# A change to a kernel

A Trainium2 kernel in raw Bass. Each change is traced through the code before it is run; then its result is given, and at the end why.

## The inputs

From the reference program:

~~~python
D_MODEL = 1024
BATCH = 1
SEQ = 2048
DEPTH = 1
CHUNK = 64
RMS_EPS = 1e-6
GDN_HEADS = 8
GDN_DK = 128
GDN_DV = 128
GDN_CONV = 4
SWA_HEADS = 16
SWA_KV_HEADS = 2
SWA_HEAD_DIM = 64
SWA_WINDOW = 128
SWA_BAND_CHUNKS = SWA_WINDOW // CHUNK
REL_BUCKETS = 32
REL_MAX_DIST = 128
GDN_QK_W = GDN_HEADS * GDN_DK
GDN_V_W = GDN_HEADS * GDN_DV
GDN_CONV_CH = 2 * GDN_QK_W + GDN_V_W
SWA_Q_W = SWA_HEADS * SWA_HEAD_DIM
SWA_KV_W = SWA_KV_HEADS * SWA_HEAD_DIM
IN_SPLITS = (GDN_QK_W, GDN_QK_W, GDN_V_W, GDN_HEADS, GDN_HEADS, GDN_V_W,
             SWA_Q_W, SWA_KV_W, SWA_KV_W, SWA_Q_W, D_MODEL, D_MODEL)
D_IN = sum(IN_SPLITS)
SPLIT_POINTS = tuple(int(v) for v in np.cumsum(IN_SPLITS)[:-1])
kernel_name = "hybrid_gdn_swa_sink_gated_merge"
_drawn_inputs = setup_inputs
def setup_inputs(seed: int = 0) -> dict:
    key = jax.random.key(seed)
    ks = jax.random.split(key, 14)
    f32 = jnp.float32
    nrm = jax.random.normal
    x = nrm(ks[0], (BATCH, SEQ, D_MODEL), f32)
    norm_w = 1.0 + 0.02 * nrm(ks[1], (DEPTH, D_MODEL), f32)
    w_in = nrm(ks[2], (DEPTH, D_MODEL, D_IN), f32) * D_MODEL ** -0.5
    conv_w = nrm(ks[3], (DEPTH, GDN_CONV, GDN_CONV_CH), f32) * GDN_CONV ** -0.5
    a_log = jnp.log(jax.random.uniform(ks[4], (DEPTH, GDN_HEADS), f32, minval=1.0, maxval=16.0))
    dt = jnp.exp(jax.random.uniform(ks[5], (DEPTH, GDN_HEADS), f32,
                                    minval=math.log(1e-3), maxval=math.log(1e-1)))
    dt_bias = dt + jnp.log(-jnp.expm1(-dt))
    gdn_norm_w = 1.0 + 0.02 * nrm(ks[6], (DEPTH, GDN_DV), f32)
    attn_sinks = nrm(ks[7], (DEPTH, SWA_HEADS), f32)
    w_o_a = nrm(ks[8], (DEPTH, GDN_V_W, D_MODEL), f32) * GDN_V_W ** -0.5
    w_o_b = nrm(ks[9], (DEPTH, SWA_Q_W, D_MODEL), f32) * SWA_Q_W ** -0.5
    w_out = nrm(ks[10], (DEPTH, D_MODEL, D_MODEL), f32) * D_MODEL ** -0.5
    rel_bias = 0.5 * nrm(ks[11], (REL_BUCKETS, SWA_HEADS), f32)
    final_norm_w = 1.0 + 0.02 * nrm(ks[12], (D_MODEL,), f32)
    return {"x": x, "norm_w": norm_w, "w_in": w_in, "conv_w": conv_w, "a_log": a_log,
            "dt_bias": dt_bias, "gdn_norm_w": gdn_norm_w, "attn_sinks": attn_sinks,
            "w_o_a": w_o_a, "w_o_b": w_o_b, "w_out": w_out, "rel_bias": rel_bias,
            "final_norm_w": final_norm_w}
def setup_inputs(seed=0):
    import zlib
    import numpy as np
    out = dict(_drawn_inputs(seed))
    spreads = {}
    factors = {'norm_w': 4.999, 'gdn_norm_w': 8.0, 'attn_sinks': 8.0, 'final_norm_w': 2.887}
    for name, (base, spread) in spreads.items():
        noise = np.random.default_rng([zlib.crc32(name.encode()), seed]).standard_normal(out[name].shape)
        drawn = base * np.exp(spread * noise) if base else spread * noise
        out[name] = __import__('jax').numpy.asarray(drawn.astype(out[name].dtype))
    for name, factor in factors.items():
        out[name] = (out[name] * factor).astype(out[name].dtype)
    return out
~~~

## The kernel

This version passes the check below. Parts that the changes do not touch are left out, as marked.

~~~python
from contextlib import ExitStack
import numpy as np
import concourse.bass as bass
from concourse import mybir
P = 128
D = 1024
KT = D // P
SEQ = 2048
TB = 512
NB = SEQ // TB
NT = TB // P
H = 8
CH = 64
NC = TB // CH
DH = 64
CONV = 4
TILE = KT * P
EPS = 1e-6
NEG = -3.0e38
BL = 32
LEVELS = 4
HEAD_TILES = 6
# ... lines 23 to 35 left out
def tile_uses():
    uses = [("pro", 0, i) for i in range(PRO_TILES)]
    for b in range(NB):
# ... lines 39 to 42 left out
        if b + 1 < NB:
# ... lines 44 to 47 left out
USE = {use: n for n, use in enumerate(USES)}
WEIGHTS = list(dict.fromkeys((kind, i) for kind, _, i in USES))
WEIGHT = [WEIGHTS.index((kind, i)) for kind, _, i in USES]
TILES = len(WEIGHTS)
FRESH = [WEIGHT.index(f) == n for n, f in enumerate(WEIGHT)]
# ... lines 53 to 65 left out
def state_steps(n1, t):
    return (n1 - 1) * NT + t + 1 - max(0, n1 - 1 - (NB - 1) * H)
def powers(n1, l):
    return (n1 - 1) * (LEVELS + 1) + l
# ... lines 70 to 76 stand in the diff
    def __init__(self, eng, sem, base):
        self.eng, self.sem, self.base, self.k = eng, sem, base, 0
    def inc(self, ins):
        self.k += 1
        ins.then_inc(self.sem, 1)
    def sync(self):
        self.eng.wait_ge(self.sem, self.base + self.k)
    def link(self, ins):
        self.inc(ins)
        self.sync()
def build_program(nc, x, x_turned, w_tiles, w_ba, norm_w, gdn_norm_w, decay_bias, step_const, bias, final_w, masks, saved, sum_rows, out):
    with ExitStack() as ctx:
        def sb(name, shape, dt=F32):
            return ctx.enter_context(nc.sbuf_tensor(name, shape, dt))
        def sem(name, n=None):
            if n is None:
                return ctx.enter_context(nc.semaphore(name))
            return [ctx.enter_context(nc.semaphore(f"{name}{i}")) for i in range(n)]
# ... lines 95 to 105 left out
        kb = sb("kb", [P, CH + TB])
        vb = sb("vb", [P, CH + TB])
        vwin = sb("vwin", [P, NC, P])
        zraw = sb("zraw", [P, 3, CONV - 1 + TB])
        hist = sb("hist", [P, H, 3, CONV - 1])
# ... lines 111 to 113 left out
        qpl = sb("qpl", [P, NT, CH])
# ... lines 115 to 120 left out
        stacked = sb("stacked", [P, BL])
        sums_t = sb("sums_t", [NT * H, P])
        sums_at = sb("sums_at", [P, 2, NT, H])
# ... lines 124 to 130 stand in the diff
        nea = sb("nea", [P, H])
        ba = sb("ba", [P, NT, 2 * H])
        pa = sb("pa", [P, 6, NT, H])
# ... lines 134 to 151 left out
        mx = sb("mx", [P, NT])
        nmx = sb("nmx", [P, NT])
        psum_row = sb("psum_row", [P, NT])
        esink = sb("esink", [P, NT])
# ... lines 156 to 164 left out
        HALVES = ((0, CH), (CH, P))
        BLOCKS = tuple(slice(r, r + BL) for r in range(0, P, BL))
        CORNERS = ((BLOCKS[0], BLOCKS[1]), (BLOCKS[2], BLOCKS[3]))
        def blocks(ap):
            return ap.rearrange("p (t c) -> p t c", t=NT)
        z_sb = blocks(area2[:, 4 * TB:4 * TB + NT * CH])
        inner = blocks(area2[:, 4 * TB + NT * CH:5 * TB])
        yt, vt = inner[:, :, 0:BL], inner[:, :, BL:2 * BL]
        ptt = chunks(scratch(5))
        f_blk, u_blk, fu_blk, p_blk = ptt[:, :, 0:BL], ptt[:, :, BL:2 * BL], ptt[:, :, 0:2 * BL], ptt[:, :, 2 * BL:3 * BL]
        od = blocks(area2[:, 6 * TB:6 * TB + NT * CH])
        t11 = blocks(area2[:, 6 * TB + NT * CH:7 * TB])
        tt = chunks(scratch(8))
# ... lines 178 to 183 left out
        lg = dec_n
        pts = chunks(scratch(2))
# ... lines 186 to 200 left out
        bank = [ctx.enter_context(nc.psum_tensor(f"bank{i}", [P, TB], F32)) for i in range(6)]
        last_banks = ctx.enter_context(nc.psum_tensor("last_banks", [P, 2, TB], F32))
        bank += [last_banks[:, i, :] for i in range(2)]
        def bch(i):
            return bank[i][:, :].rearrange("p (t c) -> p t c", t=NT)
        def pv(b):
            return b[:, 0:NT * CH].rearrange("p (t c) -> p t c", t=NT)
# ... lines 208 to 247 left out
        step_in = sem("step_in")
# ... lines 249 to 275 left out
        merge_product = sem("merge_product")
        merge_act = sem("merge_act")
        merge_dve = sem("merge_dve")
# ... lines 279 to 283 left out
        qs_done = sem("qs_done")
# ... lines 285 to 293 left out
        qo_ready = sem("qo_ready")
        rqo_ready = sem("rqo_ready")
        on_ready = sem("on_ready")
# ... lines 297 to 302 stand in the diff
        pts_ready = sem("pts_ready", 2)
        pv_done = sem("pv_done", 2)
        pv_read = sem("pv_read", 2)
# ... lines 306 to 320 left out
        row_mean = sem("row_mean")
        row_rstd = sem("row_rstd")
        row_final = sem("row_final")
# ... lines 324 to 330 stand in the diff
        block = ctx.enter_context(nc.Block())
        @block.sync
        def _(sp):
# ... lines 334 to 341 left out
            for n in range(len(USES)):
# ... lines 343 to 348 left out
                else:
                    if FRESH[n - SLOTS]:
                        sp.wait_ge(w_saved[s], 16 * saves(n - SLOTS))
                    first = WEIGHT.index(f)
                    sp.wait_ge(w_saved[first % SLOTS], 16 * saves(first))
                    sp.wait_ge(tile_done, n - SLOTS + 1)
                    sp.dma_start(w_sl[:, s, :, :].rearrange("p a n -> p (a n)").bitcast(F32), saved[f]).then_inc(w_in[s], 16)
            for t in range(NT):
                sp.wait_ge(row_half, t + 1)
                sp.wait_ge(row_final, t + 1)
                sp.dma_start(out[NB - 1][:, t, :], y_out[:, t, :]).then_inc(y_stored, 16)
            sp.wait_ge(y_stored, (NB - 1 + NT) * 16)
        @block.gpsimd
        def _(pool):
            pool.memset(kb[:, :], 0.0).then_inc(zeroed, 1)
# ... lines 364 to 382 left out
            def decays(h, n1):
# ... lines 384 to 386 left out
                pool.tensor_tensor(exponent[:, :, :].rearrange("p t (a c) -> p t a c", a=2),
                                   sums_row[:, :, :].rearrange("p t (a c) -> p t a c", a=2),
                                   sums_at[:, :, :, h, None].rearrange("p a t o -> p t a o").to_broadcast([P, NT, 2, CH]),
                                   ALU.subtract).then_inc(row_read, 1)
                pool.wait_ge(row_read, n1)
                pool.tensor_tensor(exponent[:, :, :], exponent[:, :, :], mk[:, MASKED:MASKED + 1, :].to_broadcast([P, NT, P]),
                                   ALU.add).then_inc(gup_ready, 1)
            def head(h, n1, last):
# ... lines 395 to 399 left out
                if not last:
                    pool.wait_ge(nmx_ready[1], n1)
# ... lines 402 to 431 left out
        def _(act):
# ... lines 433 to 443 left out
            def high_part(n):
# ... lines 445 to 448 left out
                act.activation(w_sl[:, s, 0, :], w_raw[:, f % 2, :], ACT.Copy).then_inc(hi_ready, 1)
# ... lines 450 to 464 left out
            def rstd_rows(j):
                act.wait_ge(bc_done, j + 1)
                act.activation(rstd_x, bank[7][:, :], ACT.Copy).then_inc(bc_ready, 1)
            def h_high(j, k):
# ... lines 469 to 471 left out
                act.activation(hT_hi[:, k, :], h32[k % 2], ACT.Copy).then_inc(h_hi, 1)
# ... lines 473 to 482 left out
            act.activation(nea[:, :], db[:, 0, :], ACT.Exp).then_inc(const_ready, 1)
            act.dma_start(fw[:, :], final_w).then_inc(fw_in, 16)
            def prologue(b):
                n = USE["pro", b, 0]
                b1 = b + 1
                ch = Chain(act, act_pro, b * ACT_PRO)
                act.wait_ge(ba_product, b1)
                act.activation(ba_t, bank[7][:, :], ACT.Copy).then_inc(ba_copied, 1)
                yield
                after(act, ot_done, b * H)
                ch.inc(act.activation(kb[:, 0:CH], kb[:, TB:TB + CH], ACT.Copy))
                ch.link(act.activation(vb[:, 0:CH], vb[:, TB:TB + CH], ACT.Copy))
                product(n)
                act.activation(kb[:, CH:CH + TB], bank[bank_of(n)][:, :], ACT.Copy).then_inc(z_read[bank_of(n)], 1)
# ... lines 497 to 499 left out
                ch.inc(act.activation(pa[:, 2, :, :], ba[:, :, 0:H], ACT.Exp, scale=-1.0))
                act.activation(pa[:, 3, :, :], pa[:, 1, :, :], ACT.Exp).then_inc(exps, 1)
                product(n + 1)
                act.activation(vb[:, CH:CH + TB], bank[bank_of(n + 1)][:, :], ACT.Copy).then_inc(z_read[bank_of(n + 1)], 1)
# ... lines 504 to 507 left out
                for v, bk in enumerate((7, 6)):
                    act.wait_ge(vwin_t, b * 2 + v + 1)
                    act.activation(vwin[:, v * NT:(v + 1) * NT, :], bch(bk), ACT.Copy).then_inc(vwin_ready, 1)
                yield
                act.wait_ge(cums, 2 * b + 1)
                act.activation(sc_all[:, EGC:ETAIL + 1, :, :].rearrange("p q t h -> p (q t h)"),
                               bank[7][:, 0:3 * NT * H], ACT.Exp).then_inc(ecums, 1)
                act.activation(sums_at[0:CH, 1, :, :].rearrange("p t h -> p (t h)"), bank[7][0:CH, 3 * NT * H:4 * NT * H], ACT.Copy)
                act.activation(sums_t[:, :], bank[7][0:NT * H, P:2 * P], ACT.Copy).then_inc(rows_ready, 1)
# ... lines 517 to 521 left out
                act.activation(sums_at[:, 0, :, :].rearrange("p t h -> p (t h)"), sums_col, ACT.Copy)
                act.activation(sums_at[CH:P, 1, :, :].rearrange("p t h -> p (t h)"), sums_col[CH:P], ACT.Copy).then_inc(ecums, 1)
                load_row(b, 0)
                assert ch.k == ACT_PRO
                yield
            def load_row(b, h):
# ... lines 528 to 530 left out
                act.dma_start(sums_row[:, :, :], sum_rows.rearrange("(t h) c -> h t c", h=H)[h:h + 1].to_broadcast([P, NT, P])
                              ).then_inc(row_moved, 16)
            def project(b, h):
                par, n1, n = h % 2, b * H + h + 1, USE["head", b, h * HEAD_TILES]
# ... lines 535 to 541 stand in the diff
                after(act, head_dve_done, n1 - 2)
                after(act, ot_done, n1 - 2)
                def conv_exp(i):
                    act.wait_ge(conv_ready[i], n1)
                    act.activation(ez[i % 2], qkv[:, par, i, :], ACT.Tanh, scale=0.5).then_inc(tanh_z[i], 1)
                def conv_in(i):
                    bk = bank_of(n + i)
                    product(n + i)
                    act.activation(zraw[:, i, CONV - 1:], bank[bk][:, :], ACT.Copy).then_inc(z_read[bk], 1)
# ... lines 551 to 575 left out
                act.activation(qbd[0:DH, :, 0:CH], zq[0:DH, 0:NT], ACT.Copy, scale=DH ** -0.5)
                act.activation(qbd[DH:P, :, CH:P], zq[DH:P, 0:NT], ACT.Copy, scale=DH ** -0.5)
                act.activation(qpl[:, :, :], zq[:, NT:NC], ACT.Copy, scale=DH ** -0.5).then_inc(z_read[bk], 1)
# ... lines 579 to 605 left out
            def head(par, n1, fill):
                n4, n5 = ((n1 - 1) * i for i in (NT, LEVELS))
                sc = scs[:, par, :, :]
# ... lines 609 to 614 left out
                def scaled(dst, src, scale, ready):
                    for t in range(NT):
                        ins = act.activation(dst[:, t, :], src[:, t, :], ACT.Copy, scale=scale[:, t:t + 1])
                    ins.then_inc(ready, 1)
                squares(ssq[:, 1, :], bch(3), ssq_ready[1], 1, junk_k)
                act.wait_ge(gup_ready, n1)
                act.activation(dec, exponent[:, :, :], ACT.Exp).then_inc(dec_ready, 1)
                squares(ssq[:, 0, :], bch(2), ssq_ready[0], 0, junk_q)
# ... lines 623 to 625 left out
                scaled(kd, bch(3), ksc, kd_ready)
                act.wait_ge(f_ready, n1)
                for r in BLOCKS:
                    ins = act.activation(f_blk[r], tt[r, :, r], ACT.Copy)
                ins.then_inc(pt0_ready, 1)
                if n1 <= H:
                    act.wait_ge(ft_done, n1)
                    act.activation(od[CH:P], bch(5)[CH:P, :, 0:CH], ACT.Copy).then_inc(od_ready, 1)
                else:
                    fill(1)
                act.wait_ge(tr_done[2], n1)
# ... lines 637 to 649 stand in the diff
                softmax_exp(0)
                fill(1)
                probs_copy(0)
# ... lines 653 to 658 stand in the diff
                def state(t):
                    if t or n1 > H:
                        act.wait_ge(qs_done, read_steps(n1, t))
                        act.activation(o1_sb[:, t % 2, :], bank[2][:, 0:P], ACT.Copy, scale=sc[:, EGC, t:t + 1]
                                       ).then_inc(o1_ready, 1)
                    act.wait_ge(y_done, n4 + (t + 1))
                    act.activation(y_sb[:, t % 2, :], bank[5][:, 0:P], ACT.Copy).then_inc(y_ready, 1)
# ... lines 666 to 688 left out
            first = project(0, 0)
            next(first)
            next(first)
            next(first)
            next(pro)
            next(first)
            next(first)
            next(pro)
            next(first)
            next(first)
            next(pro)
            for _ in first:
                pass
            for b in range(NB):
# ... lines 703 to 709 left out
                more = b + 1 < NB
# ... lines 711 to 735 left out
                for c in range(KT):
# ... lines 737 to 741 left out
                    act.activation(oa_hi[:, c, :], gate[2 * c], ACT.Copy, scale=0.5).then_inc(m_hi, 1)
# ... lines 743 to 753 left out
                if not more:
                    def scale_half(t):
                        act.wait_ge(row_rstd, t + 1)
                        act.activation(y_out[:, t, 0:TB], y_out[:, t, 0:TB], ACT.Copy, scale=sty[:, 4 + t:5 + t]).then_inc(row_half, 1)
# ... lines 758 to 761 left out
                        act.wait_ge(row_ssq, t + 1)
                    for t in range(NT):
                        act.wait_ge(row_added, t + 1)
# ... lines 765 to 773 stand in the diff
                    act.activation(junk_y, y_out[:, t, :], ACT.Square, accum_out=sty[:, t:t + 1]).then_inc(y_ssq, 1)
                    act.wait_ge(y_ssq, b * NT + (t + 1))
                first = project(b1, 0)
                for _ in range(6):
                    next(first, None)
                act.wait_ge(y_ready2, b1)
                act.dma_start(out[b], y_out).then_inc(y_stored, 16)
                for _ in first:
                    pass
        @block.vector
        def _(dve):
            dve.wait_ge(zeroed, 5)
            def copy(dst, src):
                return dve.tensor_scalar(dst, src, 1.0, None, ALU.mult)
            def norm_x(j):
                dve.wait_ge(x_ssq, (j + 1) * NT - 1)
                dve.tensor_scalar(st4[:, 8:12], st4[:, 0:4], 1.0 / D, EPS, ALU.mult, ALU.add).then_inc(x_mean, 1)
                dve.wait_ge(x_rstd, j + 1)
                dve.tensor_tensor(diag_x, mk[:, IDENT:IDENT + 1, :].to_broadcast([P, NT, P]),
                                  st4[:, 4:8, None].to_broadcast([P, NT, P]), ALU.mult).then_inc(x_diag, 1)
# ... lines 794 to 815 left out
            dve.tensor_reduce(st4[:, last:last + 1], junk_y, AX, ALU.add).then_inc(dve_init, 1)
# ... lines 817 to 819 left out
            dve.tensor_reduce(stacked[:, :], mk[:, IDENT, :].rearrange("p (a c) -> p c a", c=BL), AX, ALU.add).then_inc(dve_init, 1)
# ... lines 821 to 832 left out
            def prologue(b):
# ... lines 834 to 836 left out
                dve.tensor_copy(ba[:, :, :], bch(6)[:, :, 0:2 * H]).then_inc(ba_read, 1)
                dve.wait_ge(ba_read, 2 * b + 1)
                dve.tensor_tensor(ba[:, :, :], bch(6)[:, :, 2 * H:4 * H], ba[:, :, :], ALU.add).then_inc(ba_read, 1)
# ... lines 840 to 847 left out
                dve.tensor_scalar(w, e, 1.0, None, ALU.add).then_inc(sp_in, 1)
# ... lines 849 to 859 left out
                dve.tensor_tensor(sc_all[:, G, :, :], y, nea[:, None, :].to_broadcast([P, NT, H]), ALU.mult).then_inc(g_ready, 1)
                assert ch.k == DVE_PRO, ch.k
            def scalars(b, h):
                n1 = b * H + h + 1
                dve.wait_ge(ecums, 2 * (b + 1))
                copy(scs[:, h % 2, :, :], sc_all[:, :, :, h]).then_inc(sc_ready, 1)
            def project(b, h):
                par, n1, hh, n = h % 2, b * H + h + 1, h, USE["head", b, h * HEAD_TILES]
                ch = Chain(dve, dve_proj, (n1 - 1) * DVE_PROJ)
                def silu(i, z, dst, ready):
                    dve.wait_ge(tanh_z[i], n1)
                    dve.scalar_tensor_tensor(dst, ez[i % 2], 1.0, z, ALU.add, ALU.mult).then_inc(ready, 1)
# ... lines 872 to 877 left out
                dve.wait_ge(step_in, n1 * 32)
# ... lines 879 to 911 left out
            def head(b, hh, fill):
                par, n1 = hh % 2, b * H + hh + 1
# ... lines 914 to 916 left out
                sc = scs[:, par, :, :]
                if b:
                    dve.wait_ge(s_kept, n1 - H)
                    copy(s_cur[:, 0, :], s_all[:, hh, :]).then_inc(s0_ready, 1)
# ... lines 921 to 923 left out
                dve.tensor_scalar(ssk[:, :], ssq[:, 1, :], 4 * EPS, None, ALU.add).then_inc(ssk_ready, 1)
                dve.wait_ge(dec_ready, n1)
                ch.inc(dve.tensor_tensor(dec_n, dec, mk[:, NEGSTRICT:NEGSTRICT + 1, :].to_broadcast([P, NT, P]), ALU.mult))
                dve.wait_ge(rk_ready, n1)
                dve.wait_ge(ssk_ready, n1)
                ch.inc(dve.scalar_tensor_tensor(kn[:, :], rk[:, :], 0.5, ssk[:, :], ALU.mult, ALU.mult))
# ... lines 930 to 933 left out
                for t in range(NT):
                    ins = dve.scalar_tensor_tensor(tt[:, t, :], bch(6)[:, t, :], bj[:, t:t + 1], dec_n[:, t, :],
# ... lines 936 to 939 left out
                def first_powers():
                    dve.wait_ge(pt0_ready, n1)
                    dve.transpose(p_blk, f_blk)
                    dve.tensor_tensor(u_blk, f_blk, stacked[:, None, :].to_broadcast([P, NT, BL]), ALU.add).then_inc(powers_ready, 1)
                def turned_corner():
                    dve.wait_ge(f_ready, n1)
                    for a in BLOCKS[0:2]:
                        for c in BLOCKS[2:4]:
                            ins = dve.transpose(od[c, :, a], tt[a, :, c])
                    ins.then_inc(od_ready, 1)
                def attention():
                    dve.wait_ge(qk_done, n1)
                    for t in range(NT):
                        ins = dve.scalar_tensor_tensor(attn[:, t, :], bch(7)[:, t, :], bj[:, t:t + 1], dec[:, t, :],
# ... lines 954 to 956 left out
                    ch.link(dve.tensor_scalar(qo[:, 0, :], ssq[:, 0, :], 4 * EPS, None, ALU.add))
                    ch.inc(dve.reciprocal(iq2[:, :], qo[:, 0, :]))
                def level(l):
                    dve.wait_ge(powers_done, powers(n1, l))
                    dve.transpose(p_blk, bch(6)[:, :, 0:BL])
                    if l < LEVELS:
                        ins = copy(f_blk, bch(6)[:, :, 0:BL])
                    if l > 1:
                        dve.wait_ge(powers_ready, powers(n1, l))
                        ins = dve.tensor_tensor(u_blk, bch(6)[:, :, BL:2 * BL], u_blk, ALU.add)
                    ins.then_inc(powers_ready, 1)
                def diagonal():
                    dve.wait_ge(powers_ready, powers(n1, LEVELS + 1))
                    dve.wait_ge(powers_done, powers(n1, LEVELS + 1))
                    ch.link(dve.tensor_tensor(u_blk, bch(6)[:, :, BL:2 * BL], u_blk, ALU.add))
                    dve.transpose(vt, u_blk).then_inc(merge_dve, 1)
                    for r in BLOCKS:
                        ins = copy(tt[r, :, r], u_blk[r])
# ... lines 975 to 1001 stand in the diff
                    ch.link(dve.reciprocal(rden[:, :], den[:, :]))
                    dve.tensor_tensor(lg, lg, rden[:, :, None].to_broadcast([P, NT, P]), ALU.mult).then_inc(prob_ready[g], 1)
                def gated(g):
                    dve.wait_ge(z_read[bank_of(zb_n)], reads_before(zb_n) + 1)
                    dve.wait_ge(pv_done[g], n1)
                    part = slice(g * NT * CH, (g + 1) * NT * CH)
                    dve.tensor_tensor(zb[:, par, part], bank[3 if g else 4][:, 0:NT * CH], zb[:, par, part], ALU.mult).then_inc(pv_read[g], 1)
# ... lines 1009 to 1011 left out
                logits(0)
# ... lines 1013 to 1020 left out
                diagonal()
                if b == 0:
                    fill(1)
# ... lines 1024 to 1033 stand in the diff
                        dve.wait_ge(ks_done, read_steps(n1, t))
                        dve.scalar_tensor_tensor(r_sb[:, :], bank[5][:, 0:P], negc[:, t:t + 1], vr[:, t, :], ALU.mult, ALU.add
                                                 ).then_inc(r_ready, 1)
                    if t != 2:
# ... lines 1038 to 1042 left out
                    if b + 1 < NB or t + 1 < NT:
                        dve.wait_ge(ds_done, state_steps(n1, t))
                        if b or t:
                            ins = dve.scalar_tensor_tensor(s_cur[:, (t + 1) % 2, :], s_cur[:, t % 2, :], sc[:, EGL, t:t + 1], bank[6][:, 0:P],
                                                           ALU.mult, ALU.add)
                        else:
                            ins = copy(s_cur[:, 1, :], bank[6][:, 0:P])
                        ins.then_inc(s_ready, 1)
                    dve.wait_ge(ay_done, n4 + (t + 1))
                    if b or t:
                        dve.wait_ge(o1_ready, read_steps(n1, t))
                        ins = dve.tensor_tensor(o_sb[:, t, :], bank[7][:, 0:P], o1_sb[:, t % 2, :], ALU.add)
                    else:
                        ins = copy(o_sb[:, 0, :], bank[7][:, 0:P])
# ... lines 1057 to 1064 left out
                if b + 1 < NB:
                    dve.wait_ge(s_ready, state_steps(n1, NT - 1))
                    copy(s_all[:, hh, :], s_cur[:, 0, :]).then_inc(s_kept, 1)
                dve.wait_ge(sso_ready, n1)
                ch.link(dve.tensor_tensor(qo[:, 1, :], sso[:, :], iq2[:, :], ALU.mult))
                dve.tensor_scalar(qo[:, 1, :], qo[:, 1, :], 1.0 / (P * P), EPS, ALU.mult, ALU.add).then_inc(qo_ready, 1)
# ... lines 1071 to 1073 left out
                ch.link(dve.tensor_scalar(obh, zb[:, par, :], 0.5, None, ALU.mult))
                ch.inc(dve.scalar_tensor_tensor(ob_lo[:, hh, :], zb[:, par, :], 0.5,
# ... lines 1076 to 1078 left out
                dve.tensor_tensor(o_sb, o_sb, fo[:, :, None].to_broadcast([P, NT, P]), ALU.mult).then_inc(on_ready, 1)
# ... lines 1080 to 1082 left out
                zat = za[:, par, :]
# ... lines 1084 to 1087 left out
                assert ch.k == DVE_HEAD, ch.k
            prologue(0)
            for i, _ in enumerate(project(0, 0)):
                if i == 9:
                    scalars(0, 0)
            for b in range(NB):
# ... lines 1094 to 1119 left out
                for c in range(KT):
# ... lines 1121 to 1126 left out
                    dve.tensor_tensor(gate[2 * c], gate[2 * c], gate[2 * c + 1], ALU.add).then_inc(merged_ready, 1)
# ... lines 1128 to 1135 left out
                if not more:
                    def add(t, half_n, added):
                        half_row = y_out[:, t, half_n * TB:(half_n + 1) * TB]
                        dve.tensor_tensor(half_row, bank[OUT_BANKS[half_n][t]][:, :], half_row, ALU.add).then_inc(added, 1)
                    def mean(t):
                        dve.wait_ge(row_ssq, NT + t + 1)
                        dve.scalar_tensor_tensor(sty[:, 8 + t:9 + t], sty[:, t:t + 1], EPS, sty[:, 12 + t:13 + t], ALU.add, ALU.add).then_inc(row_mean, 1)
# ... lines 1143 to 1175 left out
                first = project(b1, 0)
# ... lines 1177 to 1180 left out
                dve.tensor_scalar(sty[:, 8:12], sty[:, 0:4], 1.0 / D, EPS, ALU.mult, ALU.add).then_inc(y_mean, 1)
# ... lines 1182 to 1188 left out
        def _(pe):
# ... lines 1190 to 1247 left out
            def sum_decays(b):
# ... lines 1249 to 1251 left out
                for i, m in enumerate((UPTO, ONES, AFTER, HALF_REST)):
# ... lines 1253 to 1263 left out
            def head(b, par, n1, fill):
                n4, n5 = ((n1 - 1) * i for i in (NT, LEVELS))
                q, k, vv = (qkv[:, par, i, :] for i in range(3))
                def transposes(i, src):
                    pe.wait_ge(silu_ready[i], n1)
                    for t in range(NT):
                        ins = pe.transpose(bch(2 + i)[:, t, :], src[:, t * P:(t + 1) * P], ident)
# ... lines 1271 to 1273 left out
                for dst, src, done in ((bch(6), k, kk_done), (bch(7), q, qk_done)):
# ... lines 1275 to 1281 left out
                def apply(l):
                    c0, c1 = (0 if l <= LEVELS else BL), (2 * BL if l > 1 else BL)
                    pe.wait_ge(powers_ready, powers(n1, l))
                    for t in range(NT):
                        for r in BLOCKS:
                            ins = pe.matmul(bch(6)[r, t, c0:c1], p_blk[r, t, :], fu_blk[r, t, c0:c1], start=True, stop=True)
                    ins.then_inc(powers_done, 1)
                def inner_in():
                    pe.wait_ge(merge_dve, merges(n1, 1))
                    if b == 0:
                        pe.wait_ge(od_ready, n1)
                    for t in range(NT):
                        for a, c in CORNERS:
                            ins = pe.matmul(bch(5)[c, t, 0:BL], tt[a, t, c], vt[a, t, :], start=True, stop=True)
                    ins.then_inc(merge_product, 1)
                def inner_out():
                    pe.wait_ge(merge_act, merge_copies(n1, 1))
                    pe.wait_ge(attn_ready, n1)
                    for t in range(NT):
                        for a, c in CORNERS:
                            ins = pe.matmul(bch(7)[a, t, 0:BL], yt[c, t, :], u_blk[c, t, :], start=True, stop=True)
                    ins.then_inc(merge_product, 1)
                def merge_in():
# ... lines 1305 to 1317 stand in the diff
                        ins = pe.matmul(bch(6 + t % 2)[0:CH, t // 2, 0:CH], t11[lo:hi, t // 2, :], z_sb[lo:hi, t // 2, :], start=True, stop=True)
                    ins.then_inc(t12_done, 1)
                def logits_padded():
                    pe.wait_ge(kd_ready, n1)
                    for t in range(NT):
                        ins = pe.matmul(bch(3)[:, t, :], qbd[:, t, :], kb[:, t * CH:t * CH + P], start=True, stop=True)
                    ins.then_inc(lg_done[0], 1)
                def logits_quarters():
# ... lines 1326 to 1333 stand in the diff
                    pe.wait_ge(vr_ready if g == 0 else pv_read[0], n1)
                    for t in range(NT):
                        ins = pe.transpose(bch(4)[:, t, :], lg[:, t, :], ident)
                    ins.then_inc(prt_done[g], 1)
                def values(g):
# ... lines 1339 to 1346 stand in the diff
                    for t in range(NT):
                        ins = pe.transpose(bch(5)[:, t, :], tt[:, t, :], ident)
                    ins.then_inc(ft_done, 1)
# ... lines 1350 to 1364 left out
                for t in range(NT):
                    c = slice(t * P, (t + 1) * P)
                    if b or t:
# ... lines 1368 to 1370 left out
                            pe.wait_ge(s0_ready, n1 - H)
                        pe.matmul(bank[5][:, 0:P], k[:, c], s_cur[:, t % 2, :], start=True, stop=True).then_inc(ks_done, 1)
                        if t:
# ... lines 1374 to 1379 stand in the diff
                        pe.wait_ge(full_ready, n1)
                    if b or t:
                        pe.wait_ge(r_ready, read_steps(n1, t))
# ... lines 1383 to 1386 left out
                    pe.matmul(bank[5][:, 0:P], tt[:, t, :], first_rows, start=True, stop=True).then_inc(y_done, 1)
# ... lines 1388 to 1391 left out
                    if b + 1 < NB or t + 1 < NT:
# ... lines 1393 to 1404 left out
                for t in range(NT):
                    ins = pe.transpose(bch(4)[:, t, :], o_sb[:, t, :], ident)
# ... lines 1407 to 1428 left out
            for i, _ in enumerate(project(0, 0)):
# ... lines 1430 to 1435 left out
            for b in range(NB):
                more = b + 1 < NB
# ... lines 1438 to 1502 left out
def relative_buckets():
    nb, dist = 16, 128
    rel = np.arange(2 * CH)[None, :] - CH - np.arange(CH)[:, None]
    n = np.abs(rel)
    exact = nb // 2
    large = exact + (np.log(np.maximum(n, 1) / exact) / np.log(dist / exact) * (nb - exact)).astype(np.int32)
    return ((rel > 0) * nb + np.where(n < exact, n, np.minimum(large, nb - 1))).astype(np.int32)
def kernel(x, norm_w, w_in, conv_w, a_log, dt_bias, gdn_norm_w, attn_sinks, w_o_a, w_o_b, w_out, rel_bias, final_norm_w):
    import concourse.bacc as bacc
    from concourse.bass_utils import run_bass_kernel_spmd
    x, norm_w, w_in, conv_w, a_log, dt_bias, gdn_norm_w, attn_sinks, w_o_a, w_o_b, w_out, rel_bias, final_norm_w = (
        np.asarray(a) for a in (x, norm_w, w_in, conv_w, a_log, dt_bias, gdn_norm_w, attn_sinks, w_o_a, w_o_b, w_out,
                                rel_bias, final_norm_w))
    f32 = np.float32
    w = w_in[0]
    at = np.cumsum([0, D, D, D, H, H, D, D, 2 * DH, 2 * DH, D, D, D])
    (qa, ka, va, b_a, a_a, z_a, qb, kb_, vb_, z_b, g_a, g_b) = (w[:, at[i]:at[i + 1]] for i in range(12))
    def tile(m):
        return m.reshape(KT, P, P).transpose(1, 0, 2).reshape(P, TILE)
    def head(m, h):
        return m[:, h * P:(h + 1) * P]
    pair = np.arange(D).reshape(2, H, DH).transpose(1, 0, 2).reshape(-1)
    qb, z_b, wob = qb[:, pair], z_b[:, pair], w_o_b[0][pair]
    w_ba = np.concatenate([b_a, a_a], axis=1).reshape(KT, P, 2 * H).transpose(1, 0, 2)
# ... lines 1527 to 1533 left out
    for n in range(2):
        for q in range(NT):
            m = w_out[0][2 * q * P:(2 * q + 2) * P, n * TB:(n + 1) * TB]
            tiles.append(m.reshape(2, P, TB).transpose(1, 0, 2).reshape(P, TILE))
# ... lines 1538 to 1551 stand in the diff
                      -1.0 * ((s > j) & (s < CH)), np.where(s > j, NEG, 0.0)]).astype(f32).transpose(1, 0, 2)
    xb = x[0].reshape(NB, NT, P, D).transpose(0, 2, 1, 3)
    ins = {
        "x": xb,
        "x_turned": x[0].reshape(NB, TB, KT, P).transpose(0, 3, 2, 1),
        "w_tiles": w_tiles,
        "w_ba": w_ba,
        "norm_w": norm_w[0].reshape(KT, P).T,
        "gdn_norm_w": gdn_norm_w[0][:, None],
        "decay_bias": np.broadcast_to(np.stack([a_log[0], dt_bias[0]])[None], (P, 2, H)),
        "step_const": step_const,
        "bias": bias,
        "final_w": np.broadcast_to(final_norm_w[None], (P, D)),
# ... lines 1565 to 1568 left out
    for name, a in ins.items():
        a = np.ascontiguousarray(a)
        arrays[f"in_{name}"] = a
        args.append(nc.dram_tensor(f"in_{name}", a.shape, mybir.dt.from_np(a.dtype), kind="ExternalInput").ap())
    out = nc.dram_tensor("out_y", (NB, P, NT, D), F32, kind="ExternalOutput").ap()
# ... lines 1574 to 1578 left out
    return np.ascontiguousarray(y.transpose(0, 2, 1, 3)).reshape(1, SEQ, D)
~~~

## The check

Each version is built for the chip and then run in the instruction-level simulator with its race detector on. The run must end, and the outputs must be finite and agree with the reference within bounds. A version can fail by a data race, a semaphore race, a deadlock, NaN or inf, wrong values, a read of memory that it has not written, or a refusal by the build. The simulator fills memory that was never written with NaN and refuses most reads of bytes that still belong to an earlier tile. The race detector takes semaphore waits and drains, with what follows from them, as order. Queue order serves between TensorE's matmuls and transposes, except in the row-tile case below; on another engine it does not order a compute instruction's write after an earlier compute instruction's read, whatever the distance. It also counts as data races, when nothing orders them, two engines on one PSUM bank and 32-partition quadrant, reads included; two matmuls from different row tiles of one tiling mode into one bank and quadrant; and two Pool instructions in which different Q7 cores both read or both write the same 16 partitions, the cores being counted from each operand's start partition. A wait on an engine's compute instruction covers its earlier compute instructions. Most reads of SBUF or PSUM bytes last written under another tensor's name are refused, padding included.

## Change 1, to the kernel above

~~~diff
--- before.py
+++ after.py
@@ -70,7 +70,7 @@
 def merges(n1, step):
     return (n1 - 1) * 3 + step
 def merge_copies(n1, step):
-    return (n1 - 1) * 2 + step
+    return (n1 - 1) * 3 + step
 def xt_loads(j, k):
     return (j - 1) * KT // XT_SLOTS + k // XT_SLOTS + 1
 class Chain:
@@ -124,7 +124,7 @@
         sums_row = sb("sums_row", [P, NT, P])
         fw = sb("fw", [P, D])
         bias_sb = sb("bias_sb", [P, 2, 2, P])
-        stc = sb("stc", [P, 2, 3 * CONV + 1])
+        stc = sb("stc", [P, 2, 3 * CONV + 2])
         nw = sb("nw", [P, KT])
         gnw = sb("gnw", [P, 1])
         db = sb("db", [P, 2, H])
@@ -297,6 +297,7 @@
         ot_done = sem("ot_done")
         lg_done = sem("lg_done", 2)
         nmx_ready = sem("nmx_ready", 2)
+        lg_read = sem("lg_read")
         exp_ready = sem("exp_ready", 2)
         prob_ready = sem("prob_ready", 2)
         prt_done = sem("prt_done", 2)
@@ -324,7 +325,7 @@
         y_stored = sem("y_stored")
         dve_init, dve_pro, dve_proj, dve_head = sem("dve_init"), sem("dve_pro"), sem("dve_proj"), sem("dve_head")
         act_pro = sem("act_pro")
-        DVE_PRO, DVE_HEAD, DVE_PROJ, ACT_PRO = 11, 20, 10, 3
+        DVE_PRO, DVE_HEAD, DVE_PROJ, ACT_PRO = 11, 18, 10, 3
         def after(eng, s, n):
             if n > 0:
                 eng.wait_ge(s, n)
@@ -535,7 +536,7 @@
                 after(act, nmx_ready[1], n1 - 2)
                 after(act, exp_ready[1], n1 - 2)
                 act.dma_start(stc[:, par, :], step_const[h]).then_inc(step_in, 16)
-                act.dma_start(bias_sb[:, par, :, :], bias[n1 - 1]).then_inc(step_in, 16)
+                act.dma_start(bias_sb[:, par, :, :], bias[h]).then_inc(step_in, 16)
                 if h:
                     load_row(b, h)
                 yield
@@ -637,13 +638,18 @@
                 scaled(vr, bch(4), kn, vr_ready)
                 if n1 <= H:
                     fill(1)
-                sink = stc[:, par, 3 * CONV:3 * CONV + 1]
+                sinks = [stc[:, par, 3 * CONV + odd:3 * CONV + odd + 1] for odd in range(2)]
                 def softmax_exp(g):
                     act.wait_ge(nmx_ready[g], n1)
                     for t in range(NT):
                         act.activation(lg[:, t, :], lg[:, t, :], ACT.Exp, bias=nmx[:, t:t + 1],
                                        accum_out=psum_row[:, t:t + 1])
-                    act.activation(esink[:, :], nmx[:, :], ACT.Exp, bias=sink).then_inc(exp_ready[g], 1)
+                    if g:
+                        for odd in range(2):
+                            ins = act.activation(esink[:, odd:NT:2], nmx[:, odd:NT:2], ACT.Exp, bias=sinks[odd])
+                    else:
+                        ins = act.activation(esink[:, :], nmx[:, :], ACT.Exp, bias=sinks[0])
+                    ins.then_inc(exp_ready[g], 1)
                 def probs_copy(g):
                     act.wait_ge(prt_done[g], n1)
                     act.activation(pts, bch(4), ACT.Copy).then_inc(pts_ready[g], 1)
@@ -653,6 +659,9 @@
                 fill(1)
                 act.wait_ge(merge_product, merges(n1, 1))
                 act.activation(yt, bch(5)[:, :, 0:BL], ACT.Copy).then_inc(merge_act, 1)
+                act.wait_ge(merge_product, merges(n1, 2))
+                a, c = CORNERS[1]
+                act.activation(tt[a, :, c], bch(7)[a, :, 0:BL], ACT.Copy).then_inc(merge_act, 1)
                 act.wait_ge(merge_product, merges(n1, 3))
                 act.activation(t11[:, 0:NT // 2], bch(7)[:, 0:NT // 2, 0:CH], ACT.Copy).then_inc(merge_act, 1)
                 fill(1)
@@ -765,9 +774,10 @@
                         act.activation(junk_y[:, TB:D], y_out[:, t, TB:D], ACT.Square, scale=float(D) ** -0.5,
                                        accum_out=sty[:, t:t + 1]).then_inc(row_ssq, 1)
                         act.wait_ge(row_ssq, NT + t + 1)
-                        if t:
-                            scale_half(t - 1)
-                    scale_half(NT - 1)
+                        if t == 1:
+                            scale_half(0)
+                    for t in range(1, NT):
+                        scale_half(t)
                     break
                 act.wait_ge(res_ready, b1)
                 for t in range(NT):
@@ -975,27 +985,39 @@
                     ins.then_inc(diag_ready, 1)
                 def inner_corners():
                     dve.wait_ge(merge_product, merges(n1, 2))
-                    for a, c in CORNERS:
-                        ins = copy(tt[a, :, c], bch(7)[a, :, 0:BL])
-                    ins.then_inc(merge_dve, 1)
+                    a, c = CORNERS[0]
+                    copy(tt[a, :, c], bch(7)[a, :, 0:BL]).then_inc(merge_dve, 1)
                 def corner():
                     dve.wait_ge(t12_done, n1)
                     copy(tt[0:CH, :, CH:P].rearrange("p (j o) c -> p j o c", o=2),
                          last_banks[0:CH, :, :].rearrange("p o (j c) -> p j o c", c=P)[:, 0:NT // 2, :, 0:CH]).then_inc(full_ready, 1)
-                sink = stc[:, par, 3 * CONV:3 * CONV + 1]
+                sinks = [stc[:, par, 3 * CONV + odd:3 * CONV + odd + 1] for odd in range(2)]
                 def logits(g):
                     dve.wait_ge(lg_done[g], n1)
                     if g:
                         dve.wait_ge(prt_done[0], n1)
-                        ch.inc(dve.tensor_tensor(lg, bch(3), bias_sb[:, par, 1:2, :].to_broadcast([P, NT, P]), ALU.add))
+                        for odd in range(2):
+                            ins = dve.tensor_tensor(lg[:, odd:NT:2, :], bch(3 - odd)[:, odd:NT:2, :],
+                                                    bias_sb[:, par, odd:odd + 1, :].to_broadcast([P, NT // 2, P]), ALU.add)
+                        ins.then_inc(lg_read, 1)
+                        dve.wait_ge(lg_read, n1)
                     else:
                         dve.wait_ge(f_ready, n1)
-                        ch.inc(dve.tensor_tensor(lg[:, 0, :], bank[3][:, 0:P], bias_sb[:, par, 0, :], ALU.add))
-                        ch.inc(dve.tensor_tensor(lg[:, 1:NT, :], bch(3)[:, 1:NT, :],
-                                                 bias_sb[:, par, 1:2, :].to_broadcast([P, NT - 1, P]), ALU.add))
-                    ch.sync()
+                        first = 0 if b else 1
+                        if first:
+                            dve.tensor_scalar(lg[:, 0, 0:CH], bank[3][:, 0:CH], NEG, None, ALU.add)
+                            dve.tensor_tensor(lg[:, 0, CH:P], bank[3][:, CH:P], bias_sb[:, par, 0, CH:P], ALU.add)
+                        ins = dve.tensor_tensor(lg[:, first:NT, :], bch(3)[:, first:NT, :],
+                                                bias_sb[:, par, 0:1, :].to_broadcast([P, NT - first, P]), ALU.add)
+                        ch.inc(ins)
+                        ch.sync()
                     ch.link(dve.tensor_reduce(mx[:, :], lg, AX, ALU.max))
-                    dve.tensor_scalar(nmx[:, :], mx[:, :], sink, -1.0, ALU.max, ALU.mult).then_inc(nmx_ready[g], 1)
+                    if g:
+                        for odd in range(2):
+                            ins = dve.tensor_scalar(nmx[:, odd:NT:2], mx[:, odd:NT:2], sinks[odd], -1.0, ALU.max, ALU.mult)
+                    else:
+                        ins = dve.tensor_scalar(nmx[:, :], mx[:, :], sinks[0], -1.0, ALU.max, ALU.mult)
+                    ins.then_inc(nmx_ready[g], 1)
                 def quotient(g):
                     dve.wait_ge(exp_ready[g], n1)
                     ch.link(dve.tensor_tensor(den[:, :], psum_row[:, :], esink[:, :], ALU.add))
@@ -1024,10 +1046,10 @@
                 inner_corners()
                 dve.wait_ge(merge_product, merges(n1, 3))
                 copy(z_sb[:, 0:NT // 2], bch(5)[:, 0:NT // 2, 0:CH]).then_inc(merge_dve, 1)
+                logits(1)
                 gated(0)
                 corner()
                 fill(1)
-                logits(1)
                 dve.wait_ge(vr_ready, n1)
                 for t in range(NT):
                     if b or t:
@@ -1305,13 +1327,14 @@
                     pe.wait_ge(diag_ready, n1)
                     pe.wait_ge(od_ready, n1)
                     pe.wait_ge(merge_dve, merges(n1, 2))
+                    pe.wait_ge(merge_act, merge_copies(n1, 2))
                     for t in range(NT):
                         lo, hi = HALVES[t % 2]
                         pe.matmul(bch(7)[lo:hi, t // 2, 0:CH], tt[0:CH, t, 0:CH], ident[0:CH, 0:CH], start=True, stop=True)
                         ins = pe.matmul(bch(5)[lo:hi, t // 2, 0:CH], od[CH:P, t, :], tt[CH:P, t, CH:P], start=True, stop=True)
                     ins.then_inc(merge_product, 1)
                 def merge_out():
-                    pe.wait_ge(merge_act, merge_copies(n1, 2))
+                    pe.wait_ge(merge_act, merge_copies(n1, 3))
                     pe.wait_ge(merge_dve, merges(n1, 3))
                     for t in range(NT):
                         lo, hi = HALVES[t % 2]
@@ -1326,8 +1349,9 @@
                     pe.wait_ge(prob_ready[0], n1)
                     for t in range(NT):
                         c = (NT + t) * CH
-                        for lo, hi in HALVES:
-                            ins = pe.matmul(bch(3)[lo:hi, t, :], qpl[lo:hi, t, :], kb[lo:hi, c:c + P], start=True, stop=True)
+                        for i, (lo, hi) in enumerate(HALVES):
+                            at, end = HALVES[i ^ (t % 2)]
+                            ins = pe.matmul(bch(3 - t % 2)[at:end, t, :], qpl[lo:hi, t, :], kb[lo:hi, c:c + P], start=True, stop=True)
                     ins.then_inc(lg_done[1], 1)
                 def probs(g):
                     pe.wait_ge(prob_ready[g], n1)
@@ -1339,8 +1363,9 @@
                     pe.wait_ge(vwin_ready, (b + 1) * 2)
                     pe.wait_ge(pts_ready[g], n1)
                     for t in range(NT):
-                        for lo, hi in ((0, CH), (CH, P)):
-                            ins = pe.matmul(pv(bank[3 if g else 4])[lo:hi, t, :], vwin[:, g * NT + t, lo:hi], pts[:, t, lo:hi], start=True, stop=True)
+                        for i, (lo, hi) in enumerate(HALVES):
+                            at, end = HALVES[i ^ (g and t % 2)]
+                            ins = pe.matmul(pv(bank[3 if g else 4])[lo:hi, t, :], vwin[:, g * NT + t, lo:hi], pts[:, t, at:end], start=True, stop=True)
                     ins.then_inc(pv_done[g], 1)
                 if b == 0:
                     pe.wait_ge(f_ready, n1)
@@ -1374,6 +1399,8 @@
                             after(pe, o1_ready, read_steps(n1, t - 1))
                         else:
                             pe.wait_ge(ssq_ready[0], n1)
+                        if t == (0 if b else 1):
+                            pe.wait_ge(lg_read, n1)
                         pe.matmul(bank[2][:, 0:P], q[:, c], s_cur[:, t % 2, :], start=True, stop=True).then_inc(qs_done, 1)
                     fill(2 if t % 2 else 3)
                     if t == 0:
@@ -1538,14 +1565,10 @@
     w_tiles = np.stack(tiles)
     conv = conv_w[0].reshape(CONV, 3, H, P).transpose(2, 3, 1, 0).reshape(H, P, 3 * CONV)
     sinks = np.repeat(attn_sinks[0].reshape(2, H).T, CH, axis=1)[:, :, None]
-    step_const = np.concatenate([conv, sinks], axis=2)
+    step_const = np.concatenate([conv, sinks, np.roll(sinks, CH, axis=1)], axis=2)
     full = rel_bias[relative_buckets()].transpose(2, 0, 1)
     full = full.reshape(2, H, CH, P).transpose(1, 0, 2, 3).reshape(H, P, P)
-    bias = np.empty((NB, H, P, 2, P), f32)
-    bias[:, :, :, 0] = full
-    bias[:, :, :, 1] = full
-    bias[0, :, :, 0, 0:CH] = NEG
-    bias = bias.reshape(NB * H, P, 2, P)
+    bias = np.stack([full, np.roll(full, CH, axis=1)], axis=2).astype(f32)
     i = np.arange(P)
     s, j = i[:, None], i[None, :]
     masks = np.stack([np.eye(P), s <= j, s > j, -1.0 * (s < j), np.ones((P, P)), (s <= j) & (s // CH == j // CH),
~~~

### Trace

1. The diff in order.
- `merge_copies` goes from 2 to 3 per head; `stc` grows to 14 columns; semaphore `lg_read` is new; `DVE_HEAD` goes from 20 to 18.
- The bias DMA takes `bias[h]`.
- ACT: per-parity sinks for g=1; a new copy of `CORNERS[1]` from bank 7 into `tt`; `scale_half` calls are regrouped.
- DVE: `inner_corners` copies only `CORNERS[0]`; `logits` splits by parity, masks chunk 0 in code and uses `lg_read`; `logits(1)` moves ahead of `gated(0)` and `corner()`.
- PE: `merge_in` waits for copy 2 and `merge_out` for copy 3; `logits_quarters` puts odd t in bank 2 with halves swapped; `values(1)` reads swapped columns; `qs` waits on `lg_read`.
- Host: `step_const` and `bias` gain rolled copies.

2. Does `DVE_HEAD` = 18 match the calls? `logits(0)` had two `ch.inc` and one `link` (3) and now has one of each (2), on both arms of `first`. `logits(1)` had one inc and one link (2) and now has the link only (1). 20 − 2 = 18, and `assert ch.k == DVE_HEAD` is met.

3. `merge_act` counts. Per head: yt, corner, t11, so 3. For n1=1, `inner_out` waits 1, `merge_in` 2, `merge_out` 3; for n1=2 they wait 4, 5, 6. `merge_dve` stays at 3: `vt`, corner 0, `z_sb`. Any use of `merge_copies` in omitted lines cannot be read.

4. Can ACT and DVE collide on bank 7? DVE reads `bch(7)[0:32]`, ACT reads `bch(7)[64:96]`: different quadrants, which the Trainium skill's PSUM page allows at the same time. Both wait for `merge_product` step 2, after `inner_out`'s last matmul. `merge_in` then overwrites bank 7 after `merge_dve` 2 and `merge_act` 2, so both reads are finished.

5. ACT's new write is `tt[64:96, :, 96:128]`. Its earlier reader is `inner_in` (`tt[a, t, c]`), older in the PE queue than `inner_out`, whose increment is awaited. The b=0 transposes of `tt` raise `ft_done`, which ACT has awaited when `n1 <= H`. `turned_corner` reads rows 0–63 only and `diagonal` writes diagonal blocks only. DVE wrote these bytes before `f_ready`, which ACT has awaited. The reader `merge_in` takes `tt[CH:P, t, CH:P]` after `merge_act` 2. Closed.

6. Could the added ACT wait form a cycle? It needs `inner_out`, which needs yt's increment (just issued) and `attn_ready`. The following t11 wait already required a later product, so ACT blocks on nothing new in kind.

7. `logits_quarters` geometry. t=0: rows 0–63 to bank 3 partitions 0–63; rows 64–127 to 64–127. t=1: `i ^ 1`, so rows 0–63 go to bank 2 partitions 64–127 and rows 64–127 to 0–63. t=2 repeats t=0 and t=3 repeats t=1. Within each bank and quadrant only one row tile writes. Blocks 0, 2 of bank 3 and 1, 3 of bank 2 are filled on all 128 partitions, exactly what `bch(3 - odd)[:, odd:NT:2, :]` reads.

8. Is bank 2 free then? Its printed earlier reader is `squares(ssq[:, 0, :], bch(2), ...)` on ACT. PE waits `prob_ready[0]`, raised after DVE waited `exp_ready[0]`, raised by ACT after those squares in its strict FIFO; the check counts a wait on a compute instruction as covering the engine's earlier compute instructions. Bank 3's earlier DVE reads in `logits(0)` precede the same increment. Closed. The map `bank_of` for the filling projections is not printed.

9. The next writer of bank 2 is `qs`, at t=1 for b=0 and t=0 for b>0. The wait sits at `t == (0 if b else 1)`, hence before the first one. `lg_read` rises once per head, on the second of two adds, and n1 is the right value. Later `qs` are behind it in queue order.

10. Can the `qs` wait deadlock? `lg_read` needs `lg_done[1]` and `prt_done[0]`. DVE formerly ran `logits(1)` before the first `r_ready`, which PE awaits inside the same trip, so the quarters must already be issued ahead of that wait, while the printed part of the trip issues none between `qs` and it. DVE at this point does not need `qs`.

11. Does the earlier `logits(1)` deadlock? It now precedes `gated(0)`, `corner` and `fill(1)`. `logits_quarters` waits only `prob_ready[0]`; `probs(0)` waits that and `vr_ready`; `merge_out` needs DVE's `z_sb` copy, which is still earlier. `pv_read[0]` is awaited by `probs(1)`, which needs `logits(1)` anyway; `full_ready` is awaited in the state loop. The remaining hazard is a PE fill ahead of the quarters depending on DVE's later fill; the PE call order is omitted, so this stays open.

12. Buffers of the moved `logits(1)`. `lg` was read by `probs(0)`; `prt_done[0]` is awaited. `nmx` of group 0 was used before `exp_ready[0]`, awaited in `quotient(0)`. `mx` was read by the multiply behind `nmx_ready[0]`, which ACT awaited before that `exp_ready[0]`. The new `lg_read` wait orders both adds before the reduce.

13. Other users of `nmx_ready[1]`, which now comes earlier. Pool then writes `exponent`, last read by ACT before `dec_ready`, which DVE had awaited long before. The `bias_sb` reload two heads on needs the bias reads, all ahead of the increment; `stc` also has `exp_ready[1]`.

14. Values. `step_const` is 12+1+1 = 14 columns, matching `stc`. `bias` is (8,128,2,128), and `bias[h]` matches `[P, 2, P]`. Rolling by 64 swaps the two head halves, as odd t does. `values(1)` takes `pts[:, t, at:end]` swapped likewise; for g=0 `g and t % 2` is 0. `esink` and `nmx` use `sinks[odd]` on columns 0,2 and 1,3.

15. The mask. For b=0, `lg[:, 0, 0:CH]` gets bank 3 plus −3e38, `CH:P` gets the true bias, and slots 1..3 follow: all of `lg` is written and finite. For b>0 all four slots use bias 0, equal to the former second copy.

16. `scale_half`: order 0,1,2,3 is kept, so `row_half` counts match SP's. Each waits `row_rstd` t+1, and the squares reading the same half were awaited through `row_ssq`. Later squares wait on `row_added`; whether an omitted DVE line holds `row_added` back for `row_half` is not visible.

17. Weighing: no race, count or value fault is found in the printed lines. The riskiest new access is the use of bank 2 for odd logits, closed by `pe.wait_ge(prob_ready[0], n1)` before and `pe.wait_ge(lg_read, n1)` after. The residual doubt is a deadlock through unprinted PE order. The forecast is a pass.

Verdict before the run: it passes the check (chance of passing: 83 in 100).

### Result

The version passed the check.

## Why change 1 passed

A near version failed with a data race:

~~~text
PsumBankConflict: PSUM bank conflict (core 0): DVE READ(bank2) and the earlier PE WRITE(bank2) both use PSUM bank 2, partitions 0-31, and nothing orders them: the earlier instruction is PE instruction #4197 and engine DVE is only synchronized with PE instructions through #4189.
Prior Instruction I-18353 :  PE Matmult wait:S[ssq_ready0]>=9 out=[dt.float32@bank2_set:[[512, 128], [1, 128]]] in=[dt.float32@s_cur_set:[[256, 128], [1, 128]], dt.float32@area1_set:[[3584, 128], [1, 128]]] start_tensor_calc=True stop_tensor_calc=True tile_size=(128, 128) tile_position=(0, 0)  update:S[qs_done]++1
[cut]
~~~

From that version to this one:

~~~diff
--- before.py
+++ after.py
@@ -298,4 +298,5 @@
         lg_done = sem("lg_done", 2)
         nmx_ready = sem("nmx_ready", 2)
+        lg_read = sem("lg_read")
         exp_ready = sem("exp_ready", 2)
         prob_ready = sem("prob_ready", 2)
@@ -325,5 +326,5 @@
         dve_init, dve_pro, dve_proj, dve_head = sem("dve_init"), sem("dve_pro"), sem("dve_proj"), sem("dve_head")
         act_pro = sem("act_pro")
-        DVE_PRO, DVE_HEAD, DVE_PROJ, ACT_PRO = 11, 19, 10, 3
+        DVE_PRO, DVE_HEAD, DVE_PROJ, ACT_PRO = 11, 18, 10, 3
         def after(eng, s, n):
             if n > 0:
@@ -999,4 +1000,6 @@
                             ins = dve.tensor_tensor(lg[:, odd:NT:2, :], bch(3 - odd)[:, odd:NT:2, :],
                                                     bias_sb[:, par, odd:odd + 1, :].to_broadcast([P, NT // 2, P]), ALU.add)
+                        ins.then_inc(lg_read, 1)
+                        dve.wait_ge(lg_read, n1)
                     else:
                         dve.wait_ge(f_ready, n1)
@@ -1007,6 +1010,6 @@
                         ins = dve.tensor_tensor(lg[:, first:NT, :], bch(3)[:, first:NT, :],
                                                 bias_sb[:, par, 0:1, :].to_broadcast([P, NT - first, P]), ALU.add)
-                    ch.inc(ins)
-                    ch.sync()
+                        ch.inc(ins)
+                        ch.sync()
                     ch.link(dve.tensor_reduce(mx[:, :], lg, AX, ALU.max))
                     if g:
@@ -1044,8 +1047,8 @@
                 dve.wait_ge(merge_product, merges(n1, 3))
                 copy(z_sb[:, 0:NT // 2], bch(5)[:, 0:NT // 2, 0:CH]).then_inc(merge_dve, 1)
+                logits(1)
                 gated(0)
                 corner()
                 fill(1)
-                logits(1)
                 dve.wait_ge(vr_ready, n1)
                 for t in range(NT):
@@ -1397,4 +1400,6 @@
                         else:
                             pe.wait_ge(ssq_ready[0], n1)
+                        if t == (0 if b else 1):
+                            pe.wait_ge(lg_read, n1)
                         pe.matmul(bank[2][:, 0:P], q[:, c], s_cur[:, t % 2, :], start=True, stop=True).then_inc(qs_done, 1)
                     fill(2 if t % 2 else 3)
~~~

The delicate place is bank 2. `bch(3 - t % 2)` puts the odd chunks' second-group logits there, DVE reads them with `bch(3 - odd)`, and the `qs` matmul then writes `bank[2][:, 0:P]`.

PE queue order places the logits before `qs`, but only a semaphore can place DVE's read before `qs`. `ins.then_inc(lg_read, 1)` on the second add, the bank 2 reader, and `pe.wait_ge(lg_read, n1)` before the first `qs` do that.

The near version lacks both. Its message names a PE write of bank 2 that updates `qs_done` and waits `ssq_ready0>=9`: n1 = 9, so b = 1, head 0, t = 0. The DVE read is likely the odd add of `logits(1)`, which stood after `gated(0)`, `corner()` and `fill(1)`.

The deciding rule, in the check and the Trainium skill's PSUM page, is that two engines on one bank and quadrant need an order. The move of `logits(1)` lets the add come before that later DVE work; whether the wait would hang without the move was not run.

Entry to bank 2 is closed by `pe.wait_ge(prob_ready[0], n1)`: DVE raises it after `exp_ready[0]`, which ACT raises after its squares of `bch(2)`.

On a chip. No chip run of this version is shown, and a pass in the simulator leaves that open.

The trace in hindsight. The forecast was right. Step 9 decided it, with step 8 for entry to bank 2, and step 17 named that same access and both lines. Recounted: 20 − 2 = 18 `DVE_HEAD` calls, three `merge_act` copies a head, 14 `stc` columns, and bias (8, 128, 2, 128).

Step 10 inferred that the quarters are issued before the wait, and step 11 left the PE call order open; both rested on left-out lines. Step 13 relied on an unprinted Pool call for `exponent`, and step 16 left `row_added` open. The pass settles these for the simulator: no deadlock and no race there.

To carry over. When a PSUM bank gains a new reader on another engine, find the next matmul that writes the bank and check for a wait that covers that very read; then check that the reader's engine can reach the awaited increment without needing that matmul.
